# A change to a kernel

A Trainium2 kernel in Tile. Each change is traced through the code before it is run; then its result is given, and at the end why.

## The inputs

From the reference program:

~~~python
D_MODEL = 1024
BATCH = 1
SEQ = 512
DEPTH = 1
PLE_DIM = 256
GDN_HEADS = 4
GDN_DK = 128
GDN_DV = 128
CONV_WIDTH = 4
CHUNK = 64
DIFF_HEADS = 4
DIFF_D = 64
DIFF_DV = 2 * DIFF_D
Q_BLOCK = 128
ROPE_THETA = 500000.0
ROPE_DIM = DIFF_D // 4
N_EXPERTS = 32
TOP_K = 4
D_FF = D_MODEL
SWIGLU_LIMIT = 7.0
SWIGLU_ALPHA = 1.702
MOE_BLOCK = 128
DN_ALPHA = (2 * DEPTH) ** 0.25
DN_BETA = (8 * DEPTH) ** -0.25
LN_EPS = 1e-5
RMS_EPS = 1e-6
GDN_QK_W = GDN_HEADS * GDN_DK
GDN_V_W = GDN_HEADS * GDN_DV
DIFF_QK_W = DIFF_HEADS * 2 * DIFF_D
DIFF_V_W = DIFF_HEADS * DIFF_DV
MIX_W = GDN_V_W + DIFF_V_W
IN_SIZES = (GDN_QK_W, GDN_QK_W, GDN_V_W, GDN_V_W, GDN_HEADS, GDN_HEADS, DIFF_QK_W, DIFF_QK_W, DIFF_V_W)
IN_OFFSETS = tuple(int(o) for o in np.cumsum(IN_SIZES)[:-1])
IN_W = int(sum(IN_SIZES))
CONV_CH = 2 * GDN_QK_W + GDN_V_W
kernel_name = 'hybrid_gdn_diffattn_moe_deepnorm'
F32 = jnp.float32
_first_inputs = setup_inputs
_narrow_inputs = setup_inputs
~~~

The reference program's inputs, by name, type and shape:

~~~text
x: float32 [1, 512, 1024]
p: float32 [1, 1, 512, 256]
positions: int32 [1, 512]
w_in: float32 [1, 1024, 3592]
conv_w: float32 [1, 4, 1536]
a_log: float32 [1, 4]
dt_bias: float32 [1, 4]
gdn_norm_w: float32 [1, 128]
lam_q1: float32 [1, 64]
lam_k1: float32 [1, 64]
lam_q2: float32 [1, 64]
lam_k2: float32 [1, 64]
diff_norm_w: float32 [1, 128]
w_out: float32 [1, 1024, 1024]
ln1_g: float32 [1, 1024]
ln1_b: float32 [1, 1024]
router_w: float32 [1, 1024, 32]
router_b: float32 [1, 32]
w_gu: float32 [1, 32, 1024, 2048]
b_gu: float32 [1, 32, 2048]
w_down: float32 [1, 32, 1024, 1024]
b_down: float32 [1, 32, 1024]
ln2_g: float32 [1, 1024]
ln2_b: float32 [1, 1024]
ple_w: float32 [1, 256, 1024]
ple_gate_w: float32 [1, 1024, 1024]
ple_gate_b: float32 [1, 1024]
ln3_g: float32 [1, 1024]
ln3_b: float32 [1, 1024]
~~~

## The kernel

This version passes the check below. Parts that the changes do not touch are left out, as marked.

~~~python
import math
from contextlib import ExitStack
import numpy as np
import concourse.bass as bass
import concourse.tile as tile
from concourse import mybir
from concourse._compat import with_exitstack
F32 = mybir.dt.float32
F32R = mybir.dt.float32r
BF = mybir.dt.bfloat16
I32 = mybir.dt.int32
U32 = mybir.dt.uint32
AF = mybir.ActivationFunctionType
OP = mybir.AluOpType
# ... lines 15 to 17 left out
S = 512
D = 1024
NT = 4
NE = 32
# ... lines 22 to 24 left out
DN_ALPHA = 2.0 ** 0.25
# ... lines 26 to 30 left out
def build(ctx, tc, x, p, positions, w_in, conv_w, a_log, dt_bias, gdn_norm_w,
# ... lines 32 to 35 left out
    V, A, T, G, SY = nc.vector, nc.scalar, nc.tensor, nc.gpsimd, nc.sync
    cst = ctx.enter_context(tc.tile_pool(name="cst", bufs=1))
    s8 = ctx.enter_context(tc.tile_pool(name="s8", bufs=20))
    drp = ctx.enter_context(tc.tile_pool(name="drp", bufs=1, space=DRAM))
# ... lines 40 to 42 left out
    def slot(shape, dt=F32, name="b"):
# ... lines 44 to 48 left out
    def small(shape, name, bufs=1, dt=F32):
        return sm.tile(shape, dt, name=name, tag=name, bufs=bufs)
    def half(shape, name, dt=F32):
        return sm.tile(shape, dt, name=name, tag="h2", bufs=9)
    def const(shape, name, dt=F32):
        return cst.tile(shape, dt, name=name)
# ... lines 55 to 57 left out
        if dbg is not None and name in dbg:
            SY.dma_start(out=dbg[name], in_=ap)
    def rows(t, n, offset=0, parts=128):
# ... lines 61 to 100 left out
    G.iota(colf, pattern=[[1, 128]], base=0, channel_multiplier=0, allow_small_or_imprecise_dtypes=True)
    G.iota(pcol, pattern=[[0, 1]], base=0, channel_multiplier=1, allow_small_or_imprecise_dtypes=True)
    V.tensor_scalar(ident, colf, pcol, None, op0=OP.is_equal)
# ... lines 104 to 110 left out
        SY.dma_start(out=xt[t], in_=x[0, t * 128:(t + 1) * 128, :])
# ... lines 112 to 141 left out
    SY.dma_start(out=pvr[0:48, :], in_=conv_w[0].rearrange("t (b c) -> (t b) c", c=128))
    SY.dma_start(out=pvr[48:49, :], in_=gdn_norm_w)
    SY.dma_start(out=pvr[49:50, :], in_=diff_norm_w)
    SY.dma_start(out=wba, in_=wv[:, :, 2048:2056])
    SY.dma_start(out=posi, in_=positions.rearrange("o (t p) -> p (o t)", p=128), allow_slow_non_contiguous=True)
    for i, v in enumerate((lam_q1, lam_k1, lam_q2, lam_k2)):
        SY.dma_start(out=lamv[:, i, :], in_=rows(v, 64))
# ... lines 149 to 161 left out
    def setup():
# ... lines 163 to 165 left out
        G.iota(it(0), pattern=[[1, 2], [0, 64]], **fl)
        G.iota(it(1), pattern=[[1, 4], [0, 32]], **fl)
        G.iota(it(2), pattern=[[1, 8], [0, 16]], **fl)
        G.iota(it(3), pattern=[[0, 2], [1, 2], [0, 32]], **fl)
        G.iota(it(4), pattern=[[0, 4], [1, 2], [0, 16]], **fl)
        ps = bank([128, 512], name="pm")
# ... lines 172 to 178 left out
        V.scalar_tensor_tensor(tri, colf, pcol, blk1, op0=OP.is_ge, op1=OP.mult)
# ... lines 180 to 193 left out
        c1 = 6.28125
# ... lines 195 to 210 left out
        for i in range(2):
            V.scalar_tensor_tensor(lj[:, i], lamv[:, 2 * i], 1.0, lamv[:, 2 * i + 1], op0=OP.mult, op1=OP.mult,
                                   accum_out=ls[:, i:i + 1])
# ... lines 214 to 216 left out
    def evac_conv(nm, h, ps):
# ... lines 218 to 222 left out
        acc = half([128, S], "cacc") if nm == "gv" else st[0][:, h, :]
        A.activation(acc, ps, AF.Copy, scale=w(3))
# ... lines 225 to 238 left out
        ps = bank([128, S], name="pba")
# ... lines 240 to 250 left out
        ps = bank([128, 8, 8], name="pba2")
# ... lines 252 to 315 left out
        V.tensor_tensor(t, y, y, op=OP.mult)
        V.tensor_tensor(t, t, v, op=OP.mult)
        V.tensor_scalar(t, t, -0.5, 1.5, op0=OP.mult, op1=OP.add)
        V.tensor_tensor(y, y, t, op=OP.mult)
    def rsqrt(dst, v, scale, eps, k):
        V.tensor_scalar(v, v, scale, eps, op0=OP.mult, op1=OP.add)
        act(dst, v, AF.Ln)
        act(dst, dst, AF.Exp, scale=-0.5)
# ... lines 324 to 326 left out
    def gdn():
# ... lines 328 to 337 left out
        V.tensor_scalar(beta, beta, 0.5, 0.5, op0=OP.mult, op1=OP.add)
# ... lines 339 to 341 left out
        V.tensor_tensor(t1, t1, ldf, op=OP.min)
# ... lines 343 to 348 left out
        V.tensor_scalar(lam, lam, LAM_INIT, None, op0=OP.add)
        yield
        V.tensor_scalar(t2, t1, 2.0, None, op0=OP.add)
        V.reciprocal(t2, t2)
        V.tensor_tensor(t1, t1, t2, op=OP.mult)
        V.tensor_tensor(t2, t1, t1, op=OP.mult)
# ... lines 355 to 357 left out
        V.scalar_tensor_tensor(t3, t3, 1.0, t1, op0=OP.add, op1=OP.mult)
        V.tensor_scalar(t1, ldf, 0.0, None, op0=OP.max)
        V.scalar_tensor_tensor(ldf, t3, 2.0, t1, op0=OP.mult, op1=OP.add)
        V.scalar_tensor_tensor(ld, ld, -1.0, nea.unsqueeze(2).to_broadcast([128, 2, 8]), op0=OP.mult, op1=OP.mult)
        yield
        ps = bank([128, 2, 16], name="pg")
# ... lines 364 to 376 left out
        for j in range(len(jobs) + 1):
            nxt = None
            if j < len(jobs):
                h, src, dst, sc = jobs[j]
# ... lines 381 to 438 left out
        SY.dma_start(out=Dg, in_=dgd[0].rearrange("r u j c -> (r u) j c"))
# ... lines 440 to 452 left out
        SY.dma_start(out=dgd[1].rearrange("r u m i -> (r u) m i"), in_=DX)
        SY.dma_start(out=dgd[2].rearrange("r u i m -> (r u) i m"), in_=DX2)
        for r in range(8):
            b = slice(16 * r, 16 * r + 16)
            SY.dma_start(out=XT[b, :, b], in_=dgd[1, r].rearrange("u m i -> m u i"))
            SY.dma_start(out=X[b, :, b], in_=dgd[2, r].rearrange("u i m -> i u m"))
        yield
        for lev, msk in ((0, m32), (1, m64)):
            cur = None
            for q in range(5):
                nxt = None
                if q < 4:
                    us = quads[q]
                    nl = half([128, 4, 128], "E")
                    G.tensor_tensor(nl, NA[:, us], msk.unsqueeze(1).to_broadcast([128, 4, 128]), op=OP.mult)
                    ps = four(lambda u: nl[:, u - 4 * q], lambda u: X[:, u], q, "pny")
                    ny = half([128, 4, 128], "EG")
                    A.activation(ny, ps, AF.Copy)
# ... lines 471 to 483 left out
        for q in (0, 2, 1, 3):
# ... lines 485 to 494 left out
            A.activation(Vt, pv_, AF.Copy)
# ... lines 496 to 499 left out
            A.activation(WT[:, us], ps2, AF.Copy)
# ... lines 501 to 503 left out
        for c in range(8):
            vn, pw = {}, {}
            if c:
                for pr in range(2):
                    u = pr * 8 + c
                    pw[pr] = bank([128, 128], name="pws")
                    for hp in range(2):
                        b = slice(hp * 64, hp * 64 + 64)
# ... lines 512 to 515 left out
            for pr in range(2):
                u = pr * 8 + c
                if c:
                    vn[pr] = small([128, 128], "vn", 4)
# ... lines 520 to 522 left out
            if c < 7:
                for pr in range(2):
                    u = pr * 8 + c
                    ps = [bank([128, 128], name="pS") for _ in range(2)]
                    for hp in range(2):
                        b = slice(hp * 64, hp * 64 + 64)
                        T.matmul(ps[hp], KDc[b, u, :], vn[pr][b, :], start=True, stop=True)
                    s2 = small([128, 2, 128], "St", 4)
# ... lines 531 to 543 left out
            for pr in range(2):
# ... lines 545 to 547 left out
                if c:
                    for hp in range(2):
                        b = slice(hp * 64, hp * 64 + 64)
                        T.matmul(po[b, :], Qu[:, u, b], s_[:, hp, :], start=True, stop=False, skip_group_check=True)
                T.matmul(po, QK[:, u], v_, start=c == 0, stop=True, skip_group_check=True)
                A.activation(O[c // 2][:, pr, c % 2, :], po, AF.Copy)
                scr = half([128, 128], "scr")
                A.activation(scr, po, AF.Square, accum_out=ssq[:, (c // 2) * 4 + pr * 2 + c % 2:(c // 2) * 4 + pr * 2 + c % 2 + 1])
# ... lines 556 to 562 left out
    def rope_T(hf, st, dstd, nm):
# ... lines 564 to 568 left out
        for tp in range(2):
# ... lines 570 to 574 left out
            m = small([128, 4, 2, 4, 8], "rm", 1)
# ... lines 576 to 579 left out
            V.tensor_tensor(x1, m[:, 0], m[:, 1], op=OP.subtract)
# ... lines 581 to 587 left out
        for h in range(2):
            A.activation(dstd[0][:, 2 * hf + h, :], pst[h], AF.Copy)
# ... lines 590 to 596 left out
    def att_score(i, h):
# ... lines 598 to 603 left out
        mx = small([128, 2], "mx", 4)
        sums = small([128, 2], "sums", 4)
        pss = []
        for c in range(2):
            b = slice(c * 64, c * 64 + 64)
# ... lines 609 to 617 left out
        for c in range(2):
            act(pr[c][:, :n], pss[c][:, :n], AF.Exp, bias=mx[:, c:c + 1], scale=0.125, accum_out=sums[:, c:c + 1])
        yield
        V.reciprocal(sums, sums)
        V.tensor_scalar(sums[:, 1:2], sums[:, 1:2], lam, -1.0, op0=OP.mult, op1=OP.mult)
        V.tensor_scalar(pr[1][:, :n], pr[1][:, :n], sums[:, 1:2], None, op0=OP.mult)
        V.scalar_tensor_tensor(pr[0][:, :n], pr[0][:, :n], sums[:, 0:1], pr[1][:, :n], op0=OP.mult, op1=OP.add)
# ... lines 625 to 627 left out
    def att_av(i, h):
# ... lines 629 to 632 left out
        ps = bank([128, S], name="paT")
# ... lines 634 to 636 left out
        A.activation(aT[:, :n * 128], ps[:, :n * 128], AF.Copy)
# ... lines 638 to 643 left out
    def finish_heads(i, src, scol, pre):
        rs = small([128, 4], "rs", 2)
        rsqrt(rs, scol, 1.0 / 128.0, 1e-6, 4)
        on = half([128, 4, 128], "on")
        V.tensor_tensor(on, src, rs.unsqueeze(2).to_broadcast([128, 4, 128]), op=OP.mult)
# ... lines 649 to 651 left out
        ps = bank([128, 4, 128], name="poT")
# ... lines 653 to 656 left out
        if pre == "d":
            A.activation(ot[:, 0, 4:8, :], ps, AF.Copy, scale=dnw)
            V.scalar_tensor_tensor(ot[:, 1, 4:8, :], ps, dnw, ot[:, 0, 4:8, :], op0=OP.mult, op1=OP.subtract)
        else:
# ... lines 661 to 666 left out
            A.activation(ot[:, 0, 0:4, :], g, AF.Copy)
            V.tensor_tensor(ot[:, 1, 0:4, :], g, ot[:, 0, 0:4, :], op=OP.subtract)
        done.add((pre + "T", i))
    def gdn_out():
# ... lines 671 to 673 left out
        G.tensor_scalar(ZT[0], ZT[0], gnw, None, op0=OP.mult)
# ... lines 675 to 685 left out
    def att_avs():
        while ("dv", 1) not in done:
            yield
        for i in range(NT):
            sc = small([128, 4], "asq", 2)
            for h in range(4):
# ... lines 692 to 694 left out
                A.activation(scr, PO[i][:, h], AF.Square, accum_out=sc[:, h:h + 1])
# ... lines 696 to 704 left out
    def layer_norm(r, gb, dst, eng, halves=False):
        st = small([128, 2, 6], "bst", 2)
        mv = small([128, 2], "bmv", 2)
        rs = small([128, 1], "brs", 2)
# ... lines 709 to 712 left out
        if not halves:
            V.tensor_scalar(r, r, mv[:, 0:1], rs, op0=OP.subtract, op1=OP.mult)
            V.tensor_tensor(r, r, gb[:, 0], op=OP.mult)
            eng.tensor_tensor(dst, r, gb[:, 1], op=OP.add)
            return
        nb = small([128, 1], "bnb")
        V.tensor_scalar(nb, mv[:, 0:1], rs, -1.0, op0=OP.mult, op1=OP.mult)
        for n in range(2):
            c = slice(n * 512, n * 512 + 512)
            if n == 0:
                V.tensor_scalar(r[:, c], r[:, c], rs, nb, op0=OP.mult, op1=OP.add)
            else:
                A.activation(r[:, c], r[:, c], AF.Identity, scale=rs, bias=nb)
        for n in range(2):
            c = slice(n * 512, n * 512 + 512)
            V.tensor_tensor(r[:, c], r[:, c], gb[:, 0, c], op=OP.mult)
            V.tensor_tensor(dst[:, c], r[:, c], gb[:, 1, c], op=OP.add)
    h1d = drp.tile([S, D], F32, name="h1d")
    acc = drp.tile([S, D], F32, name="acc")
    RW = pconst([128, 8, NE], "RW")
    rb = pconst([128, NE], "rb")
    e32 = pconst([128, NE], "e32")
    OHK = pconst([128, NT, TOPK, NE], "OHK")
    Msk = pconst([128, NT, NE], "Msk", BF)
    GE = const([128, NT, NE], "GE")
# ... lines 738 to 740 left out
    tok = const([128, NT, NE, 5], "tok", BF)
    selb = const([128, 64], "selb", F32R)
    fold = const([128, 64], "fold")
    def raw_src(uid):
        e, n = divmod(uid, 12)
        if e == NE:
            if n == 0:
                return ple_w[0].rearrange("(k p) f -> p k f", p=128)
            kh, ch = divmod(n - 1, 2)
            return ple_gate_w[0].rearrange("(k p) f -> p k f", p=128)[:, 4 * kh:4 * kh + 4, ch * 512:ch * 512 + 512]
        if n < 8:
            ch, kh = divmod(n, 2)
            col = (0, 1024, 512, 1536)[ch]
            return w_gu[0, e].rearrange("(k p) f -> p k f", p=128)[:, 4 * kh:4 * kh + 4, col:col + 512]
        kh, ch = divmod(n - 8, 2)
        return w_down[0, e].rearrange("(k p) f -> p k f", p=128)[:, 4 * kh:4 * kh + 4, ch * 512:ch * 512 + 512]
    NU = NE * 12 + 5
    RAWS, PAIRS = 12, 4
    raw = [None] * RAWS
    def mload(uid, eng=SY):
        if uid < NU:
            i = uid % RAWS
            if raw[i] is None:
                raw[i] = slot([128, 4, 512], name="mr")
            r = raw[i] if uid != NE * 12 else raw[i].rearrange("p (a b) f -> p a (b f)", a=2)
            eng.dma_start(out=r, in_=raw_src(uid))
    slots = const([128, 256], "slots", BF)
    bias = const([128, 2, 512], "bias", F32R)
    dbias = const([128, 512], "dbias", F32R)
    def bias_load():
        braw = slot([128, 3, 512], name="braw")
        for hl in range(2):
            for par in range(2):
                b = slice(hl * 64 + par * 32, hl * 64 + par * 32 + 32)
                SY.dma_start(out=braw[b, 0:2], in_=b_gu[0].rearrange("e (t q f) -> e t q f", t=2, q=2)[:, :, par, :])
                SY.dma_start(out=braw[b, 2], in_=b_down[0, :, par * 512:par * 512 + 512])
        return braw
    def bias_split(braw):
        btmp = slot([128, 3, 512], F32R, name="btmp")
        V.tensor_scalar(braw[:, 1], braw[:, 1], 1.0, None, op0=OP.add)
        A.activation(btmp, braw, AF.Copy)
        for dst, c in ((bias, slice(0, 2)), (dbias, 2)):
            A.activation(dst[0:64], btmp[0:64, c], AF.Copy)
            V.tensor_sub(dst[64:128], braw[64:128, c], btmp[64:128, c])
    def late_loads():
        while ("dk", 1) not in done:
            yield
        SY.dma_start(out=RW, in_=router_w[0].rearrange("(k p) e -> p k e", p=128))
        SY.dma_start(out=rb, in_=rows(router_b, NE))
        G.iota(e32, pattern=[[1, NE]], base=0, channel_multiplier=0, allow_small_or_imprecise_dtypes=True)
        V.tensor_scalar(trs, colf, pcol, None, op0=OP.is_gt)
# ... lines 792 to 794 left out
        V.tensor_copy(tok[:, :, :, 1], pcol.to_broadcast([128, NT * NE]).rearrange("p (a b) -> p a b", a=NT))
        V.tensor_scalar(upper, pcol, 64.0, None, op0=OP.is_ge)
# ... lines 797 to 799 left out
        V.tensor_scalar(selb, colf[:, 0:64], p64[:, 1:2], None, op0=OP.is_equal)
        V.tensor_scalar(fold, colf[:, 0:64], p64[:, 1:2], None, op0=OP.is_equal)
        V.tensor_copy(slots[:, 0:128], colf)
        V.tensor_scalar(slots[:, 128:256], colf, 128.0, None, op0=OP.add)
        while ("dv", 0) not in done:
            yield
        gb = slot([128, 2, D], name="ln1")
        SY.dma_start(out=gb[:, 0], in_=rows(ln1_g, D))
        SY.dma_start(out=gb[:, 1], in_=rows(ln1_b, D))
        lnp[1] = gb
# ... lines 810 to 816 left out
    def mix_out():
# ... lines 818 to 824 left out
        for i in range(NT):
            xr = slot([128, 2, D], name="xr")
            SY.dma_start(out=xr[:, 0], in_=x[0, i * 128:(i + 1) * 128, :])
# ... lines 828 to 833 left out
            for n in range(2):
# ... lines 835 to 843 left out
                V.scalar_tensor_tensor(r[:, n * 512:(n + 1) * 512], xr[:, 0, n * 512:(n + 1) * 512], DN_ALPHA,
                                       ps.rearrange("p a b -> p (a b)"), op0=OP.mult, op1=OP.add)
            layer_norm(r, lnp[1], xr[:, 0], V if i == NT - 1 else G, i == NT - 1)
            A.dma_start(out=h1d[i * 128:(i + 1) * 128, :], in_=xr[:, 0])
            G.dma_start(out=acc[i * 128:(i + 1) * 128, :], in_=xr[:, 0])
            ready.append((i, xr))
            yield
    def routes():
        for i in range(NT):
# ... lines 853 to 858 left out
            for g in range(2):
# ... lines 860 to 862 left out
                A.activation(hT[:, 4 * g:4 * g + 4, :], ps, AF.Copy)
            yield
            ps = bank([128, NE], name="plg")
            for k in range(8):
                T.matmul(ps, hT[:, k, :], RW[:, k, :], start=k == 0, stop=k == 7)
            lg = small([128, NE], "lg", 2)
            v8 = small([128, 8], "v8", 2)
            i8 = small([128, 8], "i8", 2, U32)
            f4 = small([128, 4], "f4", 2)
# ... lines 872 to 875 left out
            V.tensor_tensor(OHK[:, i], e32.unsqueeze(1).to_broadcast([128, TOPK, NE]),
                            f4.unsqueeze(2).to_broadcast([128, TOPK, NE]), op=OP.is_equal)
            with nc.allow_low_precision("sums of four zeros and ones"):
                V.tensor_reduce(Msk[:, i], OHK[:, i].rearrange("p k e -> p e k"), axis=AX.X, op=OP.add)
            nv = small([128, 2], "nv", 2)
            V.tensor_scalar(nv[:, 0:1], v8[:, 0:1], -1.0, None, op0=OP.mult)
            act(lg, lg, AF.Exp, bias=nv[:, 0:1])
            V.scalar_tensor_tensor(GE[:, i], lg, 1.0, Msk[:, i], op0=OP.mult, op1=OP.mult, accum_out=nv[:, 1:2])
            V.reciprocal(nv[:, 1:2], nv[:, 1:2])
            V.tensor_scalar(GE[:, i], GE[:, i], nv[:, 1:2], 1.0 / DN_ALPHA, op0=OP.mult, op1=OP.mult)
# ... lines 886 to 909 left out
    ps = bank([128, NT, NE], name="prk")
    for t in range(NT):
        T.matmul(ps[:, t], trs, Msk[:, t], start=True, stop=t == 0)
        for t2 in range(t):
            T.matmul(ps[:, t], onb, Msk[:, t2], start=False, stop=t2 == t - 1)
    pc = bank([128, NE], name="pcn")
    for t in range(NT):
        T.matmul(pc, onb, Msk[:, t], start=t == 0, stop=t == NT - 1)
    cnt = const([1, NE], "cnt", I32)
    V.tensor_copy(cnt, pc[0:1, :])
    cmax = const([1, 1], "cmax", I32)
    V.tensor_reduce(cmax, pc[0:1, :], axis=AX.X, op=OP.max)
    ft = half([1, 256], "ft")
# ... lines 923 to 929 stand in the diff
    V.tensor_scalar(big[:, 0], pc[0:1, :], 64.5, None, op0=OP.is_lt)
    V.tensor_scalar(big[:, 1], pc[0:1, :], 128.5, None, op0=OP.is_lt)
# ... lines 932 to 938 stand in the diff
    V.tensor_scalar(rkm, rkm, -1.0, None, op0=OP.add)
    V.tensor_scalar(gat[:, 1], pc, 64.5, 64.0, op0=OP.is_lt, op1=OP.mult)
    V.tensor_scalar(gat[:, 0], gat[:, 1], 1.0, None, op0=OP.mult)
    V.tensor_scalar(gat[:, 1], gat[:, 1], upper, None, op0=OP.mult)
    pre.close()
    ctx.enter_context(tc.manual_schedule())
    s2 = ctx.enter_context(tc.tile_pool(name="s2", bufs=1))
    pq = ctx.enter_context(tc.tile_pool(name="pq", bufs=1, space=PSUM))
    def small(shape, name, bufs=1, dt=F32):
        return s2.tile(shape, dt, name=name, tag=name, bufs=bufs)
    rkm2 = small([128, NT, NE], "rkm2")
    V.tensor_tensor(rkm2, rkm, gat[:, 0].unsqueeze(1).to_broadcast([128, NT, NE]), op=OP.add)
    V.tensor_scalar(gat[:, 0], gat[:, 1], 64.0, 4096.0, op0=OP.mult, op1=OP.add)
    V.tensor_scalar(gat[:, 1], gat[:, 1], -64.0, 8192.0, op0=OP.mult, op1=OP.add)
    A.preload_act_table_set("silu_and_others")
    PG, PY, PT, OV = ([pq.tile([128, 512], F32, name=n + str(i)) for i in range(2)] for n in ("pg", "py", "pt", "ov"))
# ... lines 955 to 967 left out
    def mm_bias(ps, e, t, par, start=True):
        T.matmul(ps, lhs_bias(e, par), bias[:, t, :], start=start, stop=False)
    xg = small([128, D], "xg")
    G.memset(xg, 0.0)
    xa = [small([128, 2, 4, 128], "xa%d" % i, dt=F32R) for i in range(3)]
    yt = small([128, D], "yt")
    def turned(e, i):
        return xa[(4 * e + i) % 3]
    ovg = small([128, D], "ovg")
    sb = [small([128, 512], "s"), ovg[:, 0:512]]
    sT = ovg[:, 512:768].rearrange("p (a b) -> p a b", a=4)
    ovT = [small([128, 2, 4, 128], "ovT%d" % i, dt=F32R) for i in range(2)]
    def slot_table(nm):
        t = small([128, 7], nm)
        return t[:, 0:3].bitcast(I32), t[:, 3:5], t[:, 5:7]
    ovi = slot_table("ovi")
    tabs = [slot_table("idx%d" % i) for i in range(3)]
    oh = small([128, NT, 256], "oh", 1, BF)
    def one_hot(e, eng=G):
        for t in range(NT):
            for c, r in ((slice(0, 64), rkm), (slice(64, 256), rkm2)):
                eng.tensor_scalar(oh[:, t, c], slots[:, c], r[:, t, e:e + 1], None, op0=OP.is_equal)
    def table(e, oh, ps, idx, parts=(0, 5)):
        p0, p1 = parts
        ps = ps[:, 0:10].rearrange("p (a b) -> p a b", a=2)
        for j in range(2):
            for t in range(NT):
                T.matmul(ps[:, j, p0:p1], oh[:, t, 128 * j:128 * j + 128], tok[:, t, e, p0:p1], start=t == 0, stop=t == NT - 1)
        if p0 == 0:
            f = idx[2]
            V.tensor_reduce(f, ps[:, :, 0:2], axis=AX.X, op=OP.add)
            for i, c in ((0, 0), (2, 1)):
                V.tensor_scalar(idx[0][:, i:i + 1], f[:, 0:1], gat[:, c, e:e + 1], None, op0=OP.add)
            V.tensor_scalar(idx[0][:, 1:2], f[:, 1:2], 4096.0, None, op0=OP.add)
        if p1 == 5:
            V.tensor_reduce(idx[1], ps[:, :, 2:5], axis=AX.X, op=OP.add)
    def scatter_rows(at, src):
        G.indirect_dma_start(out=acc, out_offset=bass.IndirectOffsetOnAxis(ap=at, axis=0), in_=src, in_offset=None,
                             bounds_check=S - 1, oob_is_err=False, compute_op=OP.add)
    def gather_rows(at, dst):
        G.indirect_dma_start(out=dst, out_offset=None, in_=h1d,
                             in_offset=bass.IndirectOffsetOnAxis(ap=at, axis=0),
                             bounds_check=S - 1, oob_is_err=False)
    def turn4(src, ps):
        ps = ps.rearrange("p (a b) -> p a b", a=4)
        for d in range(4):
            T.transpose(ps[:, d], src[:, d * 128:(d + 1) * 128], ident)
    def parts(ps, dst, scale=None):
        ps = ps.rearrange("p (a b) -> p a b", a=4)
        if scale is None:
            A.activation(dst[:, 0], ps, AF.Copy)
            V.tensor_sub(dst[:, 1], ps, dst[:, 0])
        else:
            A.activation(dst[:, 0], ps, AF.Copy, scale=scale)
            V.scalar_tensor_tensor(dst[:, 1], ps, scale, dst[:, 0], op0=OP.mult, op1=OP.subtract)
    def split_T(src, dst, scale=None, ps=None):
        turn4(src, ps)
        parts(ps, dst, scale)
    C7 = 11.914 / (1.0 + math.exp(-11.914))
    SW = 1.702
    def silu(ps, s):
        A.activation(s, ps, AF.Silu, scale=SW)
    def act_of(s, ps, a):
        V.tensor_scalar(ps, ps, -6.0, 8.0, op0=OP.max, op1=OP.min)
        V.scalar_tensor_tensor(a, s, C7, ps, op0=OP.min, op1=OP.mult)
    ENG = [mybir.EngineType.PE, mybir.EngineType.Activation, mybir.EngineType.DVE, mybir.EngineType.Pool]
    ALL = ENG + [mybir.EngineType.SP]
    def more_x():
        for h in range(2):
            split_T(ovg[:, h * 512:(h + 1) * 512], ovT[h], ps=OV[h])
    def more_mm(e, j, lhs, hl):
        m, i = divmod(j, 2)
        if j < 8:
            if i == 0:
                mm_bias(OV[m % 2], e, m % 2, m // 2)
            mm_unit(OV[m % 2], lhs, hl, False, i == 1)
        else:
            if m == 4:
                T.matmul(OV[i], lhs_bias(e, i), dbias, start=True, stop=False)
            mm_unit(OV[i], lhs, hl, False, m == 5)
    def more_act(m):
        a = yt[:, (m // 2) * 512:(m // 2) * 512 + 512]
        if m % 2 == 0:
            silu(OV[0], a)
        else:
            act_of(a, OV[1], a)
    def more_y(i, idx):
        A.activation(ovg[:, i * 512:(i + 1) * 512], OV[i], AF.Copy, scale=idx[1][:, 1:2])
        if i == 1:
            scatter_rows(idx[0][:, 1:2], ovg)
    pairs = [[slot([128, 4, 512], F32R, name=n) for n in ("mh", "ml")] for _ in range(2)]
    for u in range(RAWS):
        if raw[u] is None:
            mload(u, A)
    pairs += [[slot([128, 4, 512], F32R, name=n) for n in ("mh", "ml")] for _ in range(PAIRS - 2)]
    def hi_of(uid):
        if uid < NU:
            A.activation(pairs[uid % PAIRS][0], raw[uid % RAWS], AF.Copy)
    def lo_of(uid):
        if uid < NU:
            hi, lo = pairs[uid % PAIRS]
            V.tensor_tensor(lo, raw[uid % RAWS], hi, op=OP.subtract)
    def ahead(u):
        hi_of(u + 3)
        lo_of(u + 2)
    def find(e):
        idx = tabs[e % 3]
        table(e, oh, PT[1], idx, (0, 5) if e else (0, 2))
        gather_rows(idx[0][:, 0:1], xg)
    def x_turn(e, h):
        if e < NE:
            turn4(xg[:, h * 512:(h + 1) * 512], PT[h])
    def x_part(e, h, k):
        if e < NE:
            ps, d = PT[h].rearrange("p (a b) -> p a b", a=4), turned(e, h)
            if k == 0:
                A.activation(d[:, 0], ps, AF.Copy)
            else:
                V.tensor_sub(d[:, 1], ps, d[:, 0])
    def evac_y(e):
# ... lines 1088 to 1102 stand in the diff
        for t in x:
            G.tensor_copy(t[:, 0, :, 64:128], t[:, 1, :, 0:64])
        G.tensor_scalar(aT[1][:, 1], aT[1][:, 0], 0.0, None, op0=OP.mult)
        for j in range(10):
            m, i = divmod(j, 2)
            prev = (m - 1) // 2
            if j and i == 0:
                A.activation(sb[(m - 1) % 2], PG[(m - 1) % 2], AF.Copy)
            ps = PT[(m - 1) % 2][:, 0:256].rearrange("p (a b) -> p a b", a=4)
            if j in (3, 7):
                silu(ps, sT)
            if j in (5, 9):
                a = aT[prev]
                act_of(sT, ps, sT)
                A.activation(a[:, 0, :, 0:64], sT, AF.Copy, scale=1.0 / SW)
                V.scalar_tensor_tensor(a[:, 0, :, 64:128], sT, 1.0 / SW, a[:, 0, :, 0:64], op0=OP.mult, op1=OP.subtract)
            ahead(u0 + j)
            hl = pairs[(u0 + j) % PAIRS]
            if j < 8:
                acc_, lhs, b = PG[m % 2], x[i], (lhs_bias(e, m // 2, 64), bias[:, m % 2, :])
            else:
                acc_, lhs, b = PY[i], aT[0], (lhs_bias(e, i, 64), dbias)
# ... lines 1125 to 1132 left out
    def many(e):
        u0 = 12 * e
        x, aT = [turned(e, 0), turned(e, 1)], [turned(e, 2), turned(e, 3)]
        for j in range(10):
            m, i = divmod(j, 2)
            prev = (m - 1) // 2
            if j in (2, 6):
                silu(PG[0], sb[prev])
            if j in (4, 8):
                act_of(sb[prev], PG[1], sb[prev])
            if j in (5, 9):
                parts(PT[prev], aT[prev], 1.0 / SW)
            ahead(u0 + j)
            hl = pairs[(u0 + j) % PAIRS]
            if j < 8:
                if i == 0:
                    mm_bias(PG[m % 2], e, m % 2, m // 2)
                mm_unit(PG[m % 2], x[i], hl, False, i == 1)
            else:
                T.matmul(PY[i], lhs_bias(e, i), dbias, start=True, stop=False, skip_group_check=True)
                mm_unit(PY[i], aT[0], hl, False, False, skip_group_check=True)
# ... lines 1154 to 1157 left out
    def over(e):
        u0 = 12 * e
        x, aT = [turned(e, 0), turned(e, 1)], [turned(e, 2), turned(e, 3)]
        idx = tabs[e % 3]
        pair = lambda j: pairs[(u0 + j) % PAIRS]
        beyond = lambda k: more_mm(e, k, ovT[k % 2 if k < 8 else k // 2 - 4], pair(k))
        for j in range(10):
            m, i = divmod(j, 2)
            prev = (m - 1) // 2
            if j in (2, 6):
                silu(PG[0], sb[prev])
            if j in (4, 8):
                act_of(sb[prev], PG[1], sb[prev])
            if j in (3, 5, 7, 9):
                more_act((j - 3) // 2)
            if j == 8:
                parts(PG[0], ovT[0], 1.0 / SW)
            if j in (5, 9):
                parts(PT[prev], aT[prev], 1.0 / SW)
            if j == 0:
                hi_of(u0 + 3)
            elif j > 1:
                hi_of(u0 + j + 2)
            lo_of(u0 + j + 2)
            if j < 8:
                if i == 0:
                    mm_bias(PG[m % 2], e, m % 2, m // 2)
                mm_unit(PG[m % 2], x[i], pair(j), False, i == 1)
            else:
                T.matmul(PY[i], lhs_bias(e, i), dbias, start=True, stop=False, skip_group_check=True)
                mm_unit(PY[i], aT[0], pair(j), False, False, skip_group_check=True)
            if j in (4, 8):
                turn4(sb[prev], PT[prev])
            if j == 7:
                turn4(yt[:, 0:512], PG[0])
            if j == 0:
                more_x()
            else:
                beyond(j - 1)
            if j == 9:
                turn4(yt[:, 512:1024], PG[1])
                parts(PG[1], ovT[1], 1.0 / SW)
                hi_of(u0 + 12)
                for k in (9, 10, 11):
                    beyond(k)
                    if k > 9:
# ... lines 1204 to 1210 stand in the diff
                x_turn(e + 1, 1)
            ahead(u0 + 10 + i)
# ... lines 1213 to 1249 stand in the diff
        G.tensor_copy(tok[:, :, :, 2], GE)
        G.tensor_tensor(r, GE, tok[:, :, :, 2], op=OP.subtract)
        G.tensor_copy(tok[:, :, :, 3], r)
# ... lines 1253 to 1269 stand in the diff
                T.transpose(ps[:, t], pin[:, t, k * 128:(k + 1) * 128], ident)
            A.activation(pT[k][:, 0], PT[k], AF.Copy)
            V.tensor_sub(pT[k][:, 1], PT[k], pT[k][:, 0])
        return pT
    def stats(sums, r, h, st):
        V.bn_stats(st[:, h], r[:, h * 512:(h + 1) * 512])
        if h == 1:
# ... lines 1277 to 1283 stand in the diff
        v = sums[:, 2:3] if third else sums[:, 1:2]
        fill = list(fill)
        def more():
            if fill:
                fill.pop(0)()
        V.tensor_scalar(v, v, 0.5 / D if third else 0.5, 0.5e-5 / DN_ALPHA ** 2, op0=OP.mult, op1=OP.add)
        more()
        V.tensor_scalar(yi[:, 0:1], v.bitcast(I32), 1, None, op0=OP.logical_shift_right)
        more()
        V.tensor_scalar(yi[:, 1:2], yi[:, 0:1], -1.0, float(0x5EF759DF - 2 ** 31), op0=OP.mult, op1=OP.add)
        y = yi[:, 1:2].bitcast(F32)
        for _ in range(3):
            V.scalar_tensor_tensor(t, y, v, y, op0=OP.mult, op1=OP.mult)
            V.scalar_tensor_tensor(z, t, -1.5, y, op0=OP.add, op1=OP.mult)
            y = z
        if third == 2:
            V.tensor_tensor(nb, sums[:, 1:2], z, op=OP.mult)
    def norm_pool(sums, r, gb, dst):
        for h in range(2):
            c = slice(h * 512, h * 512 + 512)
            A.activation(r[:, c], r[:, c], AF.Identity, scale=sums[:, 4:5], bias=sums[:, 5:6])
            for k in range(2):
                G.tensor_tensor(r[:, c], r[:, c], gb[k][:, c], op=(OP.mult, OP.add)[k])
            SY.dma_start(out=dst[:, c], in_=r[:, c])
    def norm_half(sums, r, gb, h, k, third):
        c = slice(h * 512, h * 512 + 512)
        if k == 0:
            V.scalar_tensor_tensor(r[:, c], r[:, c], sums[:, 1:2] if third else sums[:, 0:1], gb[0][:, c],
                                   op0=OP.add if third else OP.subtract, op1=OP.mult)
        else:
            V.scalar_tensor_tensor(r[:, c], r[:, c], sums[:, 4:5], gb[1][:, c], op0=OP.mult, op1=OP.add)
    def tail():
        u0 = 12 * NE
# ... lines 1317 to 1356 stand in the diff
            nb[0] += 1
            return banks[(nb[0] - 1) % 6]
        cols = oh.rearrange("p a b -> p (a b)").bitcast(F32)[:, 0:NT * 16 + 24]
        sums, fsums = ([cols[:, 16 * t + 8 * i:16 * t + 8 * i + 8] for t in range(NT)] for i in range(2))
        tl["st"] = [cols[:, NT * 16 + 12 * i:NT * 16 + 12 * i + 12].rearrange("p (a b) -> p a b", a=2) for i in range(2)]
        def turn(t, h):
            hTs[t, h] = ring[nb[1] % 5]
            nb[1] += 1
            split_T(hx[t][:, h * 512:(h + 1) * 512], hTs[t, h], ps=PT[h])
        def gate(t, c, kh):
            if kh == 0:
                pz[t, c] = bank()
                T.matmul(pz[t, c], lhs_bias(0, 0), tl["gb"][:, c, :], start=True, stop=False)
            mm_unit(pz[t, c], hTs[t, kh], wg[2 * kh + c], False, kh == 1)
        def squash(t, c):
            A.activation(th[t][:, c * 512:(c + 1) * 512], pz[t, c], AF.Tanh, scale=0.5)
        def layer_in(t, c=None):
            cs_ = slice(0, D) if c is None else slice(c * 512, c * 512 + 512)
            z, r = th[t][:, cs_], hx[t][:, cs_]
            col = fsums[t][:, 3:4] if c else fsums[t][:, 0:1]
            V.scalar_tensor_tensor(z, z, 1.0, ple[t][:, cs_], op0=OP.add, op1=OP.mult)
            V.scalar_tensor_tensor(r, r, 1.0, z, op0=OP.mult, op1=OP.add, accum_out=col)
            if c:
                V.tensor_tensor(fsums[t][:, 0:1], fsums[t][:, 0:1], col, op=OP.add)
        by_sums = set()
        def halves(t, third):
            m, gb = (fsums if third else sums)[t], tl["ln3" if third else "ln2"]
# ... lines 1384 to 1392 stand in the diff
                layer_in(t, "pq".index(o))
            elif o == "S":
                for h in range(2):
                    stats(sums[t], hx[t], h, tl["st"][0])
            elif o == "R":
                by_sums.add(t)
                stats3(fsums[t], hx[t])
            elif o in "uv":
                stats(fsums[t], hx[t], "uv".index(o), tl["st"][1])
            elif o == "N":
                scale_of(sums[t], 0, halves(t, False))
            elif o == "M":
                scale_of(fsums[t], 2)
            elif o == "W":
                scale_of(fsums[t], int(t in by_sums), halves(t, True))
            elif o in "ij":
                norm_half(sums[t], hx[t], tl["ln2"], "ij".index(o), 1, False)
            elif o in "TU":
                turn(t, "TU".index(o))
            elif o == "F":
                layer_in(t)
            elif o == "O":
                norm_pool(fsums[t], hx[t], tl["ln3"], dst)
            elif o in "xy":
                h = "xy".index(o)
                norm_half(fsums[t], hx[t], tl["ln3"], h, 1, False)
# ... lines 1419 to 1425 stand in the diff
    G.memset(ovg, 0.0)
    gate_parts()
    one_hot(0, V)
    find(0)
    gather_rows(tabs[0][0][:, 1:2], ovg)
    hi_of(0)
    hi_of(1)
    for i in range(2):
        lo_of(i)
        mload(i + RAWS)
    hi_of(2)
    table(0, oh, PT[0], tabs[0], (2, 5))
    one_hot(1, V)
    for h in range(2):
        x_turn(0, h)
# ... lines 1441 to 1446 stand in the diff
        evac_y(e - 1)
        for q in range(5):
            with tc.If(form == 2) as rest:
                next(bodies[0])
            with rest.Else():
                with tc.If(form == 1) as rest:
                    next(bodies[1])
                with rest.Else():
                    next(bodies[2])
# ... lines 1456 to 1468 stand in the diff
        'ln2_g', 'ln2_b', 'ple_w', 'ple_gate_w', 'ple_gate_b', 'ln3_g', 'ln3_b']
def kernel(**inputs):
    import concourse.bacc as bacc
    from concourse.bass_utils import run_bass_kernel_spmd
    nc = bacc.Bacc("TRN2", target_bir_lowering=False, num_devices=1)
    arrays, args = {}, []
    for name in _INS:
        a = np.ascontiguousarray(inputs[name])
        arrays[f"in_{name}_dram"] = a
        args.append(nc.dram_tensor(f"in_{name}_dram", a.shape, mybir.dt.from_np(a.dtype), kind="ExternalInput").ap())
    args.append(nc.dram_tensor("out_0_dram", (1, S, D), F32, kind="ExternalOutput").ap())
    with tile.TileContext(nc) as tc:
# ... lines 1481 to 1483 left out
~~~

## The check

Each version is built for the chip and then run in the instruction-level simulator with its race detector on. The run must end, and the outputs must be finite and agree with the reference within bounds. A version can fail by a data race, a semaphore race, a deadlock, NaN or inf, wrong values, a read of memory that it has not written, or a refusal by the build. The simulator fills memory that was never written with NaN and refuses most reads of bytes that still belong to an earlier tile. Tile gives a tile its slot at its first write; tiles of one tag take their slots in the order in which the code first writes them, while other ready work may be reordered; a deadlock over slots is found when the kernel is built. The race detector takes semaphore waits and drains, with what follows from them, as order. Queue order serves between TensorE's matmuls and transposes, except in the row-tile case below; on another engine it does not order a compute instruction's write after an earlier compute instruction's read, whatever the distance. It also counts as data races, when nothing orders them, two engines on one PSUM bank and 32-partition quadrant, reads included; two matmuls from different row tiles of one tiling mode into one bank and quadrant; and two Pool instructions in which different Q7 cores both read or both write the same 16 partitions, the cores being counted from each operand's start partition. A wait on an engine's compute instruction covers its earlier compute instructions. Most reads of SBUF or PSUM bytes last written under another tensor's name are refused, padding included.

## Change 1, to the kernel above

~~~diff
--- before.py
+++ after.py
@@ -923,7 +923,7 @@
     big = ft[:, 0:64].rearrange("p (a b) -> p a b", a=2)
     fm, fw = (ft[:, i:i + 33].rearrange("p (a b) -> p a b", a=3) for i in (64, 128))
     fp = ft[:, 192:195]
-    forms = const([1, 3], "forms", I32)
+    forms = const([1, 4], "forms", I32)
     for i in range(11):
         G.memset(fw[:, :, i], 4.0 ** i)
     G.memset(fm, 0.0)
@@ -932,7 +932,8 @@
     V.tensor_tensor(ft[:, 64:64 + NE], big[:, 0], big[:, 1], op=OP.add)
     V.tensor_tensor(fm, fm, fw, op=OP.mult)
     V.tensor_reduce(fp, fm, axis=AX.X, op=OP.add)
-    V.tensor_copy(forms, fp)
+    V.tensor_copy(forms[:, 0:3], fp)
+    V.tensor_scalar(forms[:, 3:4], cmax, 256.5, None, op0=OP.is_lt)
     rkm = const([128, NT, NE], "rkm")
     gat = const([128, 2, NE], "gat")
     V.scalar_tensor_tensor(rkm, ps, 1.0, Msk, op0=OP.add, op1=OP.mult)
@@ -1088,15 +1089,9 @@
         if e >= 0:
             for c in range(2):
                 A.activation(yt[:, c * 512:(c + 1) * 512], PY[c], AF.Copy, scale=tabs[e % 3][1][:, 0:1])
-    def add_y(e):
+    def add_y(e, i):
         if e >= 0:
-            for i in (0, 2):
-                scatter_rows(tabs[e % 3][0][:, i:i + 1], yt)
-    def next_tables(e):
-        if e + 1 < NE:
-            find(e + 1)
-        if e + 2 < NE:
-            one_hot(e + 2)
+            scatter_rows(tabs[e % 3][0][:, i:i + 1], yt)
     def few(e):
         u0 = 12 * e
         x, aT = [turned(e, 0), turned(e, 1)], [turned(e, 2), turned(e, 3)]
@@ -1204,7 +1199,7 @@
                         more_y(k - 10, idx)
             if i:
                 yield
-    def last_units(e):
+    def last_units(e, between=lambda: None):
         u0, a = 12 * e, turned(e, 3)
         for i in range(2):
             if i == 0:
@@ -1213,37 +1208,38 @@
             x_part(e + 1, 1, i)
             mload(u0 + 12 + i + RAWS)
             mm_unit(PY[i], a, pairs[(u0 + 10 + i) % PAIRS], False, True, skip_group_check=True)
+            if i == 0:
+                between()
         if e + 1 < NE:
             gather_rows(tabs[(e + 1) % 3][0][:, 1:2], ovg)
     def count(e, engines=ENG):
         return nc.values_load(cnt[0:1, e:e + 1], engines=engines)
-    def all_more(cmax):
-        qr, qs = raw[5], pairs[3]
+    def all_more():
+        qr, qs = raw[5], pairs[(12 * NE - 3) % PAIRS]
         ovr = small([128, NT], "ovr")
-        with tc.If(cmax > 256):
-            for e in range(NE):
-                n = count(e, ALL)
-                for j in (2, 3):
-                    with tc.If(n > 128 * j):
-                        V.tensor_scalar(ovr, rkm[:, :, e], -128.0 * (j - 1), None, op0=OP.add)
-                        for t in range(NT):
-                            V.tensor_scalar(oh[:, t], slots, ovr[:, t:t + 1], None, op0=OP.is_equal)
-                        table(e, oh, OV[0], ovi)
-                        gather_rows(ovi[0][:, 1:2], ovg)
-                        for u in range(12):
-                            SY.dma_start(out=qr, in_=raw_src(12 * e + u))
-                            A.activation(qs[0], qr, AF.Copy)
-                            V.tensor_sub(qs[1], qr, qs[0])
-                            if u == 0:
-                                more_x()
-                            more_mm(e, u, ovT[u % 2 if u < 8 else u // 2 - 4], qs)
-                            if u % 2 and u < 8:
-                                more_act(u // 2)
-                            if u == 7:
-                                for h in range(2):
-                                    split_T(yt[:, h * 512:(h + 1) * 512], ovT[h], 1.0 / SW, ps=OV[h])
-                            if u >= 10:
-                                more_y(u - 10, ovi)
+        for e in range(NE):
+            n = count(e, ALL)
+            for j in (2, 3):
+                with tc.If(n > 128 * j):
+                    V.tensor_scalar(ovr, rkm[:, :, e], -128.0 * (j - 1), None, op0=OP.add)
+                    for t in range(NT):
+                        V.tensor_scalar(oh[:, t], slots, ovr[:, t:t + 1], None, op0=OP.is_equal)
+                    table(e, oh, OV[0], ovi)
+                    gather_rows(ovi[0][:, 1:2], ovg)
+                    for u in range(12):
+                        SY.dma_start(out=qr, in_=raw_src(12 * e + u))
+                        A.activation(qs[0], qr, AF.Copy)
+                        V.tensor_sub(qs[1], qr, qs[0])
+                        if u == 0:
+                            more_x()
+                        more_mm(e, u, ovT[u % 2 if u < 8 else u // 2 - 4], qs)
+                        if u % 2 and u < 8:
+                            more_act(u // 2)
+                        if u == 7:
+                            for h in range(2):
+                                split_T(yt[:, h * 512:(h + 1) * 512], ovT[h], 1.0 / SW, ps=OV[h])
+                        if u >= 10:
+                            more_y(u - 10, ovi)
     tl = {}
     def gate_parts():
         r = yt[:, 0:NT * NE].rearrange("p (a b) -> p a b", a=NT)
@@ -1253,17 +1249,17 @@
         G.tensor_tensor(tok[:, :, :, 4], r, tok[:, :, :, 3], op=OP.subtract)
     def gate_bias(br):
         gb = small([128, 2, 512], "xg", dt=F32R)
-        btm = ovT[0].rearrange("p a b c -> p a (b c)")
-        V.tensor_copy(btm, br)
-        V.tensor_copy(gb[0:64], btm[0:64])
-        V.tensor_sub(gb[64:128], br[64:128], btm[64:128])
+        btm = xa[2].rearrange("p a b c -> p a (b c)")
+        G.tensor_copy(btm, br)
+        G.tensor_copy(gb[0:64], btm[0:64])
+        G.tensor_tensor(gb[64:128], br[64:128], btm[64:128], op=OP.subtract)
         tl["gb"] = gb
     def load_ln(nm, g, b, t):
         tl[nm] = t
         SY.dma_start(out=t[0], in_=rows(g, D))
         SY.dma_start(out=t[1], in_=rows(b, D))
     def turn_p(pin):
-        pT = [xa[k].rearrange("p a b c -> p a (b c)") for k in range(2)]
+        pT = [r.rearrange("p a b c -> p a (b c)") for r in (xa[0], ovT[0])]
         for k in range(2):
             ps = PT[k].rearrange("p (a b) -> p a b", a=4)
             for t in range(NT):
@@ -1277,7 +1273,7 @@
             V.bn_aggr(sums[:, 0:2], st.rearrange("p a b -> p (a b)"))
     def stats3(sums, r):
         V.tensor_scalar(sums[:, 1:2], sums[:, 0:1], -1.0 / D, None, op0=OP.mult)
-        A.activation(yt, r, AF.Square, bias=sums[:, 1:2], accum_out=sums[:, 2:3])
+        A.activation(raw[6][:, 2:4].rearrange("p a f -> p (a f)"), r, AF.Square, bias=sums[:, 1:2], accum_out=sums[:, 2:3])
     def scale_of(sums, third, fill=()):
         yi = sums[:, 6:8].bitcast(I32)
         t, z, nb = (sums[:, i:i + 1] for i in range(3, 6))
@@ -1317,40 +1313,57 @@
         two = lambda r: r.rearrange("p (a b) f -> p a (b f)", a=2)
         free = lambda i: [two(raw[i])[:, j] for j in range(2)]
         pin = raw[5].rearrange("p a f -> p (a f)")[:, 0:NT * 256].rearrange("p (t f) -> p t f", t=NT)
+        ple, hx = free(10) + free(11), free(8) + free(9)
+        for t in range(NT):
+            SY.dma_start(out=hx[t], in_=acc[128 * t:128 * t + 128, :])
         SY.dma_start(out=pin, in_=p[0, 0].rearrange("(t q) f -> q t f", q=128))
         br = raw[6][:, 0:2]
         G.memset(br, 0.0)
         for r in (0, 64):
             G.dma_start(out=br[r:r + 1].rearrange("a b c -> a (b c)"), in_=ple_gate_b)
         load_ln("ln2", ln2_g, ln2_b, free(7))
-        evac_y(NE - 1)
-        add_y(NE - 1)
-        pT = turn_p(pin)
-        ple, hx = free(10) + free(11), free(8) + free(9)
+        idx = tabs[(NE - 1) % 3]
+        where = ovT[1].rearrange("p a b c -> p a (b c)")
+        at = small([128, 2, 2], "ovr")
+        for k, c in ((0, 0), (1, 1)):
+            V.tensor_scalar(at[:, 0, k:k + 1], idx[2][:, 0:1], gat[:, c, NE - 1:NE], None, op0=OP.add)
+        V.tensor_scalar(at[:, 1], at[:, 0], -256.0, None, op0=OP.add)
+        for h in range(2):
+            w = where[:, 0, h * 256:h * 256 + 256]
+            V.tensor_scalar(where[:, 1, h * 256:h * 256 + 256], slots, at[:, h, 0:1], None, op0=OP.is_equal)
+            V.scalar_tensor_tensor(w, slots, at[:, h, 1:2], where[:, 1, h * 256:h * 256 + 256], op0=OP.is_equal, op1=OP.add)
+        pT = []
+        last_units(NE - 1, lambda: pT.extend(turn_p(pin)))
+        yp = [small([128, D], n, dt=F32R) for n in ("yt", "ovg")]
+        for c in range(2):
+            cs_ = slice(c * 512, c * 512 + 512)
+            A.activation(yp[0][:, cs_], PY[c], AF.Copy, scale=idx[1][:, 0:1])
+            V.scalar_tensor_tensor(yp[1][:, cs_], PY[c], idx[1][:, 0:1], yp[0][:, cs_], op0=OP.mult, op1=OP.subtract)
         wp = [two(w) for w in pairs[u0 % PAIRS]]
-        for t in range(NT):
+        def last_y(t):
             for c in range(2):
-                ps = (PG + OV)[(2 * t + c) % 4]
-                n = 0
+                cs_, ps = slice(c * 512, c * 512 + 512), (PY, OV)[t % 2][c]
                 for k in range(2):
-                    for (a, w) in ((0, wp[0]), (1, wp[0]), (0, wp[1])):
-                        T.matmul(ps, pT[k][:, a, t * 128:(t + 1) * 128], w[:, k, c * 512:(c + 1) * 512],
-                                 start=n == 0, stop=n == 5)
-                        n += 1
-                A.activation(ple[t][:, c * 512:(c + 1) * 512], ps, AF.Copy, scale=0.5 / DN_ALPHA)
+                    T.matmul(ps, where[:, 0, t * 128:t * 128 + 128], yp[k][:, cs_], start=k == 0, stop=k == 1)
+                if t == 0:
+                    V.tensor_tensor(hx[t][:, cs_], hx[t][:, cs_], ps, op=OP.add)
+                else:
+                    A.activation(raw[6][:, 2 + c], ps, AF.Copy)
+                    G.tensor_tensor(hx[t][:, cs_], hx[t][:, cs_], raw[6][:, 2 + c], op=OP.add)
+        def ppl(t, c):
+            n = 0
+            for k in range(2):
+                for (a, w) in ((0, wp[0]), (1, wp[0]), (0, wp[1])):
+                    T.matmul(PG[c], pT[k][:, a, t * 128:(t + 1) * 128], w[:, k, c * 512:(c + 1) * 512],
+                             start=n == 0, stop=n == 5)
+                    n += 1
+            A.activation(ple[t][:, c * 512:(c + 1) * 512], PG[c], AF.Copy, scale=0.5 / DN_ALPHA)
         gate_bias(br)
-        all_more(nc.values_load(cmax[0:1, 0:1], engines=ALL))
-        for t in range(NT):
-            SY.dma_start(out=hx[t], in_=acc[128 * t:128 * t + 128, :])
-        lo_of(u0 + 2)
-        for u in range(3, 5):
-            hi_of(u0 + u)
-            lo_of(u0 + u)
         load_ln("ln3", ln3_g, ln3_b, free(0))
         wg = [pairs[(u0 + 1 + i) % PAIRS] for i in range(4)]
         th = free(1) + free(2)
         hTs, pz = {}, {}
-        ring = [xa[2], ovT[0], ovT[1], xa[0], xa[1]]
+        ring = [xa[1], xa[2], ovT[0], ovT[1], xa[0]]
         banks = PY + OV + PG
         nb = [0, 0]
         def bank():
@@ -1384,9 +1397,17 @@
             return [lambda h=h: norm_half(m, hx[t], gb, h, 0, third and t in by_sums) for h in range(2)]
         for step in TAIL:
             t, o = int(step[1]), step[0]
-            dst = out[0, t * 128:(t + 1) * 128, :]
+            dst = out[0, t % NT * 128:(t % NT + 1) * 128, :]
             if o in "abcd":
                 gate(t, *divmod("abcd".index(o), 2))
+            elif o in "PQ":
+                ppl(t, "PQ".index(o))
+            elif o == "Y":
+                last_y(t)
+            elif o == "H":
+                hi_of(u0 + t)
+            elif o == "K":
+                lo_of(u0 + t)
             elif o in "gh":
                 squash(t, "gh".index(o))
             elif o in "pq":
@@ -1419,7 +1440,7 @@
                 c = slice(h * 512, h * 512 + 512)
                 (SY, A)[h].dma_start(out=dst[:, c], in_=hx[t][:, c])
     TAIL = (
-        "S0 N0 i0 j0 T0 U0 S1 N1 a0 b0 i1 j1 c0 T1 U1 d0 g0 h0 S2 N2 i2 j2 a1 b1 F0 R0 c1 T2 U2 d1 "
+        "P0 Y0 S0 Q0 H3 N0 P1 Q1 Y1 i0 j0 K2 P2 Q2 Y2 T0 U0 P3 Q3 Y3 H4 K3 a0 c0 S1 K4 N1 b0 i1 j1 d0 T1 U1 g0 h0 S2 N2 i2 j2 a1 b1 F0 R0 c1 T2 U2 d1 "
         "g1 h1 S3 N3 M0 i3 j3 O0 a2 b2 F1 R1 c2 T3 U3 d2 g2 h2 M1 O1 F2 R2 a3 b3 g3 M2 O2 p3 u3 c3 "
         "d3 h3 q3 v3 W3 x3 y3 "
     ).split()
@@ -1441,6 +1462,8 @@
         for k in range(2):
             x_part(0, h, k)
     words = [nc.values_load(forms[0:1, i:i + 1], engines=ENG, min_val=0, max_val=4 ** 11 - 1) for i in range(3)]
+    small_all = nc.values_load(forms[0:1, 3:4], engines=ALL, min_val=0, max_val=1)
+    small_all = {g: small_all for g in ALL}
     for e in range(NE):
         form = (words[e // 11] >> (2 * (e % 11))) & 3
         bodies = few(e), many(e), over(e)
@@ -1456,13 +1479,23 @@
             for i in range(2):
                 mload(12 * e + 2 * q + 2 + i + RAWS)
             if q == 0:
-                add_y(e - 1)
-                next_tables(e)
+                if e + 1 < NE:
+                    find(e + 1)
+                add_y(e - 1, 0)
+                if e + 2 < NE:
+                    one_hot(e + 2)
+                add_y(e - 1, 2)
             if q == 3:
                 x_turn(e + 1, 0)
                 for i in range(2):
                     x_part(e + 1, 0, i)
-        last_units(e)
+            if q == 1 and e == NE - 1:
+                tc.switch_hint(small_all, 2, "all_more")
+        if e < NE - 1:
+            last_units(e)
+    for arm in tc.Switch(small_all, 2, "all_more"):
+        if arm == 0:
+            all_more()
     tail()
 _INS = ['x', 'p', 'positions', 'w_in', 'conv_w', 'a_log', 'dt_bias', 'gdn_norm_w', 'lam_q1', 'lam_k1', 'lam_q2',
         'lam_k2', 'diff_norm_w', 'w_out', 'ln1_g', 'ln1_b', 'router_w', 'router_b', 'w_gu', 'b_gu', 'w_down', 'b_down',
~~~

### Trace

1. Hunks in order.
 - `forms` becomes [1,4]; column 3 receives `cmax < 256.5`.
 - `add_y` takes one column; `next_tables` is dropped and inlined at q == 0 as find, scatter 0, one_hot, scatter 2.
 - `last_units` gains `between`. For e = 31 it moves into `tail`, after `all_more`.
 - `all_more` loses its If, uses `pairs[(12*NE-3)%PAIRS]`, and sits in arm 0 of a Switch.
 - `gate_bias` moves from V to G, with `xa[2]` as scratch. `turn_p` uses `xa[0]`, `ovT[0]`.
 - `stats3` writes its squares to `raw[6][:, 2:4]`.
 - `tail` loads `hx` early and adds the last expert by matmuls with a one-hot `where` in `ovT[1]`. It has new tiles on tags "ovr", "yt", "ovg", and steps P, Q, Y, H, K.

2. Is the Switch the right way round? With the largest count at 256 or less, column 3 is 1, and arm 0 (`all_more`) runs only for 0. The old condition was `cmax > 256`. The sense agrees, and `max_val=1` fits. `forms[:, 0:3]` and `[:, 3:4]` together write every element that is loaded. The builder's demands on `tc.switch_hint` and the per-engine dict are not printed.

3. Does the reordered q == 0 part overwrite a live table? `find(e+1)` writes `tabs[(e+1)%3]`, while the scatters read `tabs[(e-1)%3]`, two apart modulo 3. For e = 1 these are tabs 2 and 0; for e = 30, tabs 1 and 2. `one_hot(e+2)` rewrites `oh` after `find` has read it. The two scatters into `acc` are dependent accesses to one DRAM tile. Closed.

4. Does `all_more`, now before the last two units, destroy state? u0 = 372. Units 382 and 383 use `pairs[2]` and `pairs[3]`; unit 384 sits in `pairs[0]` after `hi_of(384)` at j = 9. `qs` is `pairs[381%4]` = `pairs[1]`, consumed at j = 9. Only afterwards does `ahead(382)` do `hi_of(385)` into `pairs[1]`. The old `pairs[3]` would have held unit 383, so the changed index is needed. `qr = raw[5]` held unit 377, which is spent, and the last load is 388 into `raw[4]`. PSUM: `all_more` uses `OV` only, so the open groups in `PY` keep data and bits. `turned(31,3)` is `xa[127%3]` = `xa[1]`, untouched.

5. Are the raw tiles free at the early loads? `hx` is raw 8 and 9 (units 380, 381), `pin` is raw 5, `br` raw 6, ln2 raw 7, `ple` raw 10 and 11 (382, 383). The j = 9 step ends with `lo_of(383)`, so all are consumed. `hx` reads `acc` after the scatters of expert 30, and after those of `more_y` for 31 and of `all_more`; all are written earlier in the code on the tile `acc`. Expert 31's main rows are now absent from `acc` and must come from `last_y`.

6. Does the one-hot product equal the scatters? After the two lines on `gat`, column 0 is 4096, or 8192 for the upper half of a small expert; column 1 is 8192, or 4096 there. The scatter indices are `f + gat` in columns 0 and 2. The lines that write `tok[..., 0]` are left out; the same sum gave the row number under bound 511. `at[:,0,k]` forms both sums and `at[:,1]` subtracts 256. For h = 0, `slots` 0..255 are compared with both columns; for h = 1, with both minus 256. A row such as 300 matches 44 at h = 1, hence column 256+44. Row 4396 matches nothing. An empty slot gives 4096 or more: nothing. `where[:,0,t*128:...]` then has slots on partitions and tokens on columns, a correct `lhsT`.

7. Precision and liveness: `yp[0]` is the gated value in F32R and `yp[1]` its remainder. Both are multiplied by exact ones and summed with start at k = 0, stop at k = 1. `where[:,1]` is written before it is read as `in1`. `yp[0]` and `yp[1]` are wholly written over c = 0, 1. The old `yt` has no later reader, because `stats3` now writes `raw[6]`; old `ovg` and its views `sb`, `sT` are not named in the printed tail. V's remainder instruction has a single PSUM input, `PY[c]`, and depends on ACT's output, so the two engines' reads of the bank are ordered.

8. Tag "ovr": `at` is 4 floats per partition, as was `ovr`. Its first write comes after every use inside the Switch arm, so the one slot is not needed twice at once. Closed.

9. `turn_p` runs between units 382 and 383. It writes `xa[0]` (aT[0], last read by units 380 and 381) and `ovT[0]`, through `PT`; unit 383 reads `xa[1]`. `gate_bias` overwrites `xa[2]`, which is x[1] of expert 31 and finished by j = 7. The ring gives T0, U0 = xa1, xa2; T1, U1 = ovT0, ovT1, after Q3 and Y3; T2, U2 = xa0, xa1, after d0. No live tile is lost.

10. Weights in the tail: `last_units` does hi 385, lo 384, hi 386, lo 385. Then H3 fills `pairs[3]` (387), K2 the low part of 386, H4 `pairs[0]` (388) after Q3, then K3, K4. Gate a0 needs `pairs[1]`, c0 `pairs[2]` after K2, b0 `pairs[3]` after K3, d0 `pairs[0]` after K4. `ln3` lands in raw 0 after `lo_of(384)`. `th` overwrites raw 1 from g0 and raw 2 from g2, after K2. Steps S0..S3 each follow their Y; F0 follows P0 and Q0. For H4, `t % NT` keeps the `out` slice legal.

11. Pool work: G has no PSUM operand. In `last_y` ACT first copies `ps` to `raw[6][:, 2+c]`, which the Trainium skill's PSUM page requires. `stats3` writes the same halves; both uses are dependent accesses.

12. Does `G.tensor_tensor(gb[64:128], br[64:128], btm[64:128])` race between Q7 cores? Counted from the start partition, core 0 takes 64..79, where core 4 took them in `G.tensor_copy(btm, br)`. The subtraction reads what that copy wrote, so a dependency wait stands between them; the Trainium skill's GPSIMD page asks for exactly that wait. `gb[0:64]` touches other partitions. The next full-width Pool instruction, the `hx` add of Y1, touches no common bytes but does cover partitions 64..127 with other cores, and no printed line makes it wait on the subtraction. If the detector's rule ignores bytes and nothing orders the two, this is a race. If it concerns common bytes, nothing is wrong. This stays the main open point.

13. PSUM in the tail: `last_y` uses PY for even t and OV for odd t, `ppl` uses PG, and a0 starts a gate group after Y3. Each bank's group is closed and evacuated in code order before reuse, and all are full-height matmuls. Closed.

14. Weighing: indices, weights, tables and tile lifetimes all close. The riskiest new access is the Pool subtraction at partition 64; the read of `btm` orders it against the full-width copy, while no printed line makes the Y1 add wait on it. The Switch interface is the second unknown. The forecast is a pass, with a Pool core race as the likeliest failure.

Verdict before the run: it passes the check (chance of passing: 60 in 100).

### Result

The version passed the check. It also gave the right result on a Trainium2 chip.

## Why change 1 passed

A near version deadlocked:

~~~text
DeadlockException: Deadlock detected!
Tile yt_48661 (needed by I-48663, InstActivation from kernel.py::1346) is waiting for a slot of tag 'yt' (without tag= or offset=, a tile's tag is its name) of pool 's2' (bufs=1); all of that tag's slots are held by yt_3885.
If the tiles on a line above must be live at the same time, raise bufs= for their tag or give some of them another tag.
  line 1515, in kernel: with tile.TileContext(nc) as tc:
~~~

From that version to this one:

~~~diff
--- before.py
+++ after.py
@@ -1090,13 +1090,7 @@
             for c in range(2):
                 A.activation(yt[:, c * 512:(c + 1) * 512], PY[c], AF.Copy, scale=tabs[e % 3][1][:, 0:1])
-    def add_y(e):
+    def add_y(e, i):
         if e >= 0:
-            for i in (0, 2):
-                scatter_rows(tabs[e % 3][0][:, i:i + 1], yt)
-    def next_tables(e):
-        if e + 1 < NE:
-            find(e + 1)
-        if e + 2 < NE:
-            one_hot(e + 2)
+            scatter_rows(tabs[e % 3][0][:, i:i + 1], yt)
     def few(e):
         u0 = 12 * e
@@ -1280,5 +1274,5 @@
     def stats3(sums, r):
         V.tensor_scalar(sums[:, 1:2], sums[:, 0:1], -1.0 / D, None, op0=OP.mult)
-        A.activation(yt, r, AF.Square, bias=sums[:, 1:2], accum_out=sums[:, 2:3])
+        A.activation(raw[6][:, 2:4].rearrange("p a f -> p (a f)"), r, AF.Square, bias=sums[:, 1:2], accum_out=sums[:, 2:3])
     def scale_of(sums, third, fill=()):
         yi = sums[:, 6:8].bitcast(I32)
@@ -1370,5 +1364,5 @@
         th = free(1) + free(2)
         hTs, pz = {}, {}
-        ring = [xa[1], ovT[0], xa[0], xa[2], ovT[1]]
+        ring = [xa[1], xa[2], ovT[0], ovT[1], xa[0]]
         banks = PY + OV + PG
         nb = [0, 0]
@@ -1486,6 +1480,10 @@
                 mload(12 * e + 2 * q + 2 + i + RAWS)
             if q == 0:
-                add_y(e - 1)
-                next_tables(e)
+                if e + 1 < NE:
+                    find(e + 1)
+                add_y(e - 1, 0)
+                if e + 2 < NE:
+                    one_hot(e + 2)
+                add_y(e - 1, 2)
             if q == 3:
                 x_turn(e + 1, 0)
~~~

The likeliest break was the second tile of tag "yt" in the tail. `yp = [small([128, D], n, dt=F32R) for n in ("yt", "ovg")]` asks pool `s2` for a slot in a tag with `bufs=1`. The first `yt` must therefore have no access left after `A.activation(yp[0][:, cs_], PY[c], ...)`, the new tile's first write.

`stats3` is called later, at steps `R0`, `R1` and `R2`. The passing version sends its squares to `raw[6][:, 2:4]`, so the old `yt` is released before that write.

The near version kept `A.activation(yt, r, AF.Square, ...)`. Here `yt` is the Python name of the first tile, so `yt_3885` stayed live until those steps. They work on rows of `hx` that `last_y` completes from `yp`. The new tile waited for a slot whose release lay behind work that needed the new tile. The message names this pair: `yt_48661`, needed by I-48663, waits while `yt_3885` holds the slot of tag 'yt'.

The `stats3` line alone, among the lines that differ, alters accesses to `yt` after `yp` begins.

The version before the change also wrote `yt` in `stats3`. It was safe there because no second tile of that tag existed. The deciding rule comes from the message and the code: with one slot, no access to the old tile may lie behind work that needs the new tile. The build found the deadlock, so nothing reached a chip.

The trace in hindsight. The forecast was right. Step 7 decided it: the old `yt` "has no later reader, because `stats3` now writes `raw[6]`", which is the line that removes the deadlock. Recounted: 381 % 4 = 1, 127 % 3 = 1, 388 % 12 = 4, and the weights reach gates `a0`, `c0`, `b0`, `d0` in time.

Step 6 rested on the left-out encoding of `tok[..., 0]`, and step 13's "full-height matmuls" partly on the left-out `lhs_bias`. The build accepted the Switch interface doubted in step 2. The detector reported no race for the Pool subtraction of step 12; what cleared the Y1 add is not shown.

To carry over. When a change allocates a second tile under a one-slot tag, search all helpers for the first tile's Python name, scratch outputs included, and check that each call comes before the new tile's first write.
